# A change to a kernel

A Trainium2 kernel in Tile. Each change is traced through the code before it is run; then its result is given, and at the end why.

## The inputs

From the reference program:

~~~python
D_MODEL = 1024
BATCH = 1
SEQ = 512
DEPTH = 2
HEAD_DIM = 64
N_HEADS = D_MODEL // HEAD_DIM
ATTN_WIDTH = N_HEADS * HEAD_DIM
ATTN_SCALE = HEAD_DIM ** -0.5
N_MIXERS = 4
Q_BLOCK = 128
ROW_CHUNK = 128
REL_BUCKETS = 32
REL_MAX_DIST = 2048
DILATED_PAIRS = ((128, 1), (512, 4), (2048, 16))
SB_CLIP = 60.0
NSA_KV_HEADS = 4
NSA_GROUP = N_HEADS // NSA_KV_HEADS
NSA_KV_WIDTH = NSA_KV_HEADS * HEAD_DIM
NSA_CMP_LEN = 32
NSA_CMP_STRIDE = 16
NSA_CMP_HIDDEN = 256
NSA_SEL_BLOCK = 64
NSA_TOP_N = 16
NSA_WINDOW = 512
MOBA_BLOCK = 256
MOBA_TOP_K = 3
N_EXPERTS = 16
N_GROUPS = 4
EXPERTS_PER_GROUP = N_EXPERTS // N_GROUPS
MOE_TOP_K = 2
D_EXPERT = 256
MOE_BLOCK = 256
DEEPNORM_ALPHA = (2 * DEPTH) ** 0.25
DEEPNORM_BETA = (8 * DEPTH) ** -0.25
LN_EPS = 1e-5
NEG_INF = -1e30
FORCED_SCORE = 1e9
kernel_name = 'hybrid_sparse_attn_grouped_moe_trunk'
~~~

The reference program's inputs, by name, type and shape:

~~~text
x: float32 [1, 512, 1024]
rel_table: float32 [32, 16]
router_w: float32 [1024, 16]
router_b: float32 [16]
ln1_g: float32 [2, 1024]
ln1_b: float32 [2, 1024]
ln2_g: float32 [2, 1024]
ln2_b: float32 [2, 1024]
exp_w_gate: float32 [2, 16, 1024, 256]
exp_w_up: float32 [2, 16, 1024, 256]
exp_w_down: float32 [2, 16, 256, 1024]
dil_w_in: float32 [1, 1024, 9216]
dil_w_out: float32 [1, 1024, 1024]
sb_w_in: float32 [1, 1024, 3072]
sb_w_out: float32 [1, 1024, 1024]
nsa_w_in: float32 [0, 1024, 2608]
nsa_w_out: float32 [0, 1024, 1024]
nsa_cmp_pos_k: float32 [0, 32, 64]
nsa_cmp_w1_k: float32 [0, 2048, 256]
nsa_cmp_w2_k: float32 [0, 256, 64]
nsa_cmp_pos_v: float32 [0, 32, 64]
nsa_cmp_w1_v: float32 [0, 2048, 256]
nsa_cmp_w2_v: float32 [0, 256, 64]
moba_w_in: float32 [0, 1024, 3072]
moba_w_out: float32 [0, 1024, 1024]
~~~

## The kernel

This version passes the check below. Parts that the changes do not touch are left out, as marked.

~~~python
import math
from contextlib import ExitStack
import numpy as np
import concourse.bass as bass
import concourse.tile as tile
from concourse import mybir
from concourse._compat import with_exitstack
from concourse.masks import make_identity
F32 = mybir.dt.float32
F32R = mybir.dt.float32r
BF16 = mybir.dt.bfloat16
I32 = mybir.dt.int32
# ... lines 13 to 16 left out
DRAM = bass.MemoryType.DRAM
P = 128
T = 512
D = 1024
KT = D // P
HD = 64
H = 16
NE = 16
NG = 4
EPG = 4
FE = 256
ALPHA = 4.0 ** 0.25
EPS = 1e-5
SCALE = HD ** -0.5
# ... lines 31 to 36 left out
OVB = T // CAP - 1
# ... lines 38 to 44 left out
def dist_onehot():
    m = np.zeros((BUCKETS + 1, WB), np.float32)
    col = 0
    for width, origin, dil, every in ((W0, 255, 1, 1), (W1, 127, 4, 1), (W1, 127, 4, 4)):
        steps = origin - np.arange(width)
        ok = (steps >= 0) & (steps <= 128) & (steps % every == 0)
        b = np.where(ok, bucket(steps * dil), BUCKETS)
        m[b, col + np.arange(width)] = -1.0
        col += width
# ... lines 54 to 56 left out
def trunk_kernel(ctx, tc, A, out):
    nc = tc.nc
    pe, dve, act, pool, sp = nc.tensor, nc.vector, nc.scalar, nc.gpsimd, nc.sync
    x = A["x"].rearrange("b s d -> (b s) d")
    out = out.rearrange("b s d -> (b s) d")
    def open_pool(stack, name, bufs=1, **kw):
        return stack.enter_context(tc.tile_pool(name=name, bufs=bufs, reuse_waits="tile", **kw))
    const = ctx.enter_context(tc.tile_pool(name="const", bufs=1))
    rawp = ctx.enter_context(tc.tile_pool(name="rawp", bufs=2))
    splp = ctx.enter_context(tc.tile_pool(name="splp", bufs=4))
    xp = ctx.enter_context(tc.tile_pool(name="xp", bufs=1))
    dram = ctx.enter_context(tc.tile_pool(name="dram", bufs=1, space=DRAM))
    psA = ctx.enter_context(tc.tile_pool(name="psA", bufs=2, space=PSUM))
    psB = ctx.enter_context(tc.tile_pool(name="psB", bufs=2, space=PSUM))
    psC = ctx.enter_context(tc.tile_pool(name="psC", bufs=2, space=PSUM))
    psD = ctx.enter_context(tc.tile_pool(name="psD", bufs=2, space=PSUM))
    def bank(pl):
        return pl.tile([P, 512], F32, name="bank")
    tt, ts, stt = dve.tensor_tensor, dve.tensor_scalar, dve.scalar_tensor_tensor
    ident = const.tile([P, P], F32, name="ident")
    make_identity(nc, ident)
    def iota(shape, name, pattern, base=0, cm=0):
        t = const.tile(shape, F32, name=name)
        pool.iota(t, pattern=pattern, base=base, channel_multiplier=cm, allow_small_or_imprecise_dtypes=True)
        return t
    slot = iota([P, P], "slot", [[1, P]])
# ... lines 83 to 85 left out
    first = iota([P, NG], "first", [[-1, NG]], base=NG)
    lower = iota([P, EPG, EPG], "lower", [[1, EPG], [-1, EPG]])
    ts(lower, lower, 0.0, None, op0=ALU.is_gt)
    suffix = const.tile([P, P], F32R, name="suffix")
    ts(suffix, dif, 0.0, None, op0=ALU.is_le)
    ones_r = const.tile([P, P], F32R, name="ones_r")
    ts(ones_r, dif, -1000.0, None, op0=ALU.is_ge)
    before = const.tile([P, P], BF16, name="before")
    ts(before, dif, 0.0, None, op0=ALU.is_gt)
# ... lines 95 to 101 stand in the diff
        act.activation(view(hi), src, AF.Copy, scale=scale)
        if scale == 1.0:
            tt(view(lo), src, view(hi).bitcast(F32), op=ALU.subtract)
        else:
            stt(view(lo), src, scale, view(hi).bitcast(F32), op0=ALU.mult, op1=ALU.subtract)
    def mm3(ps, lh, ll, rh, rl, start, stop, **kw):
        pe.matmul(ps, lhsT=lh, rhs=rh, start=start, stop=False, **kw)
        pe.matmul(ps, lhsT=lh, rhs=rl, start=False, stop=False, **kw)
        pe.matmul(ps, lhsT=ll, rhs=rh, start=False, stop=stop, **kw)
    def cols(w, c0):
        return w[:, c0:c0 + 256].rearrange("(k p) c -> p k c", p=P)
    def by_rows(w):
        return w.rearrange("(k p) c -> p k c", p=P)
    chunks = []
    w_ins = (A["dil_w_in"][0], A["sb_w_in"][0])
    w_outs = (A["dil_w_out"][0], A["sb_w_out"][0])
    for l in range(2):
        for qd in range(4):
            for g in ((1, 2, 0), (0,))[l]:
                for part in range(3):
                    chunks.append((cols(w_ins[l], g * 3 * D + part * D + qd * 256), "a", 0))
        for c in range(4):
            chunks.append((by_rows(w_outs[l][c * 256:(c + 1) * 256, :]), "o", c))
        for e in range(NE):
            for i, name in enumerate(("exp_w_gate", "exp_w_up", "exp_w_down")):
                chunks.append((by_rows(A[name][l, e]), "m", 3 * e + i))
# ... lines 128 to 140 stand in the diff
            raws[at["load"]] = (raw, k)
            at["load"] += 1
    def split_to(n):
        load_to(n)
        while at["split"] < min(n, len(chunks)):
            i = at["split"]
            _, kind, j = chunks[i]
            splits[i] = split_chunk(pools["wo"] if kind == "o" and j >= 2 else splp, *raws.pop(i))
            at["split"] += 1
    def weights(ahead=1):
        i = at["use"]
        n = i + 1
        while n <= i + ahead and n < len(chunks) and chunks[n][1] == chunks[i][1]:
            n += 1
        split_to(n)
        at["use"] += 1
        return splits.pop(i)
    def split_chunk(pl, raw, k):
        halves, kh = [], k // 2
        for i in range(2):
            hi = pl.tile([P, 1024], F32R, name="whi")
            lo = pl.tile([P, 1024], F32R, name="wlo")
            split(hi, lo, raw[:, i * 1024:(i + 1) * 1024])
            halves.append([t.rearrange("p (k c) -> p k c", k=kh) for t in (hi, lo)])
        def get(k, c0, c1):
            h, l = halves[k // kh]
            return h[:, k % kh, c0:c1], l[:, k % kh, c0:c1]
        return get
    def rows_to_T(hi, lo, rows, n):
        for half in range(2):
            ps = bank(psB).rearrange("p (k t) -> p k t", k=4)
            for k in range(4):
                kk = half * 4 + k
                pe.transpose(ps[:, k, :], rows[:, kk * P:(kk + 1) * P], ident)
            split(hi, lo, ps, view=lambda t: t[:, half * 4:half * 4 + 4, n * P:(n + 1) * P])
    def rsqrt(y, v, tmp):
        ts(tmp.bitcast(I32), v.bitcast(I32), 1, None, op0=ALU.logical_shift_right)
        ts(y.bitcast(I32), tmp.bitcast(I32), -1.0, float(0x5F3759DF), op0=ALU.mult, op1=ALU.add)
        for _ in range(3):
            stt(tmp, y, v, y, op0=ALU.mult, op1=ALU.mult)
            ts(tmp, tmp, -0.5, 1.5, op0=ALU.mult, op1=ALU.add)
            tt(y, y, tmp, op=ALU.mult)
    def normalize(pl, dst, r, st, g_b, b_b):
        mv = pl.tile([P, 6], F32, name="ln_mv", bufs=2)
        dve.bn_aggr(mv[:, 0:2], st)
        ts(mv[:, 2:3], mv[:, 1:2], EPS, None, op0=ALU.add)
        rsqrt(mv[:, 3:4], mv[:, 2:3], mv[:, 4:5])
        stt(r, r, mv[:, 0:1], g_b, op0=ALU.subtract, op1=ALU.mult)
        stt(dst, r, mv[:, 3:4], b_b, op0=ALU.mult, op1=ALU.add)
    xTh = xp.tile([P, KT, T], F32R, name="xTh")
    xTl = xp.tile([P, KT, T], F32R, name="xTl")
    with ExitStack() as c:
        rp = open_pool(c, "l0r", 4)
        for n in range(4):
            r = rp.tile([P, D], F32, name="xrow")
            sp.dma_start(r, x[n * P:(n + 1) * P, :])
            rows_to_T(xTh, xTl, r, n)
    rb = const.tile([P, NE], F32, name="rb")
    rwh = const.tile([P, KT, NE], F32R, name="rwh")
    rwl = const.tile([P, KT, NE], F32R, name="rwl")
    def load_router():
        rw = const.tile([P, KT, NE], F32, name="rw")
        act.dma_start(rw, A["router_w"].rearrange("(k p) e -> p k e", p=P))
        act.dma_start(rb, bass.AP(tensor=A["router_b"].tensor, offset=A["router_b"].offset, ap=[[0, P], [1, NE]]))
# ... lines 205 to 211 stand in the diff
                    perm(srcl[:, k, :], far)[:, hs], k == 0, k == KT - 1)
        pss = [bank(psA).rearrange("p (n a) -> p n a", a=P) for _ in range(2 if halves else 0)]
        for half in range(2 if halves else 0):
            for ct in range(2):
                products(pss[ct], ct, slice(2 * half, 2 * half + 2))
        for ct in range(2):
            if not halves:
# ... lines 219 to 225 stand in the diff
                n = n2 * 2 + j
                for k in range(KT):
# ... lines 228 to 233 stand in the diff
        st2 = open_pool(c, "l0st", 2)
        dr2 = c.enter_context(tc.tile_pool(name="l0dr", bufs=2, space=DRAM))
        bias_d = dram.tile([H, P, WB], F32, name="bias_d")
        REP = P // H
        bsb = st2.tile([P, WB], F32, name="bsb", bufs=1)
        with ExitStack() as c3:
            bp = open_pool(c3, "bsetup")
            oh = bp.tile([BUCKETS + 1, WB], F32, name="oh")
            act.dma_start(oh, A["dist_onehot"])
# ... lines 243 to 247 left out
            for h in range(2):
                ps = bank(psC)
                s = slice(h * 448, (h + 1) * 448)
                pe.matmul(ps[:, :448], lhsT=tabx.rearrange("b h r -> b (h r)"), rhs=oh[:, s], start=True, stop=True)
                dve.tensor_copy(bsb[:, s], ps[:, :448])
        def write_bias(i):
            rep = P // REP
            ins = sp.dma_start(bass.AP(tensor=bias_d.tensor, offset=bias_d.offset + 2 * i * WB,
                                       ap=[[rep * WB, P], [WB, 2], [1, WB]]),
                               bsb[:, None, :].to_broadcast([P, 2, WB]))
            tc.keep_in_program_order(ins)
        sm = open_pool(c, "l0s", 2)
        KZ = []
        for i in range(2):
            ks = []
            for ct in range(2):
                kh = kz.tile([P, 2, T], F32R, name=f"kh{i}{ct}")
                kl = kz.tile([P, 2, T], F32R, name=f"kl{i}{ct}")
                for t in (kh, kl):
                    pool.memset(t[64:128, 0, :].bitcast(F32), 0.0)
                    pool.memset(t[0:64, 1, :].bitcast(F32), 0.0)
                ks.append((kh, kl))
# ... lines 270 to 275 stand in the diff
            def k_out(ct, ps):
# ... lines 277 to 288 stand in the diff
            for kb in range(2):
                col = W0 + kb * W1 if far else kb * P
                sp.dma_start(t[:, :, kb, :],
                             bass.AP(tensor=bias_d.tensor, offset=hb + col, ap=[[WB - 1, P], [P * WB, 4], [1, P]]))
            return t
        def attend(far, units, bias, acc, st):
            for pr in range(2):
                vs = slice(pr * P, (pr + 1) * P)
                for b2 in range(2):
                    po = bank(psD).rearrange("p (j h q) -> p j h q", j=2, h=2)
                    for j in range(2):
                        n = b2 * 2 + j
                        qs = slice(n * P, (n + 1) * P)
                        if far:
                            kbs = [(0, units[0], n), (1, units[1], n)]
                        else:
                            kbs = [(1 - i, units[0], n - i) for i in (1, 0) if n - i >= 0]
                        b0 = kbs[0][0]
                        S = bank(psC).rearrange("p (b h k) -> p b h k", b=2, h=2)
                        if far or len(kbs) == 1:
                            for kb, (Q, K, V), kn in kbs:
                                ks = slice(kn * P, (kn + 1) * P)
                                Qh, Ql = Q[pr]
                                Kh, Kl = K[pr]
                                mm3(S[:, kb], Qh[:, qs], Ql[:, qs], Kh[:, :, ks], Kl[:, :, ks], True, True)
                        else:
                            Q, K, V = units[0]
                            Qh, Ql = Q[pr]
                            kv = [t[:, :, (n - 1) * P:(n + 1) * P].rearrange("p h (b k) -> p b h k", b=2) for t in K[pr]]
                            mm3(S, Qh[:, qs], Ql[:, qs], *kv, True, True)
                        sb = sm.tile([P, 2, 2, P], F32, name="Sb")
                        for h in range(2):
                            hh = pr * 2 + h
                            dve.tensor_tensor_reduce(out=sb[:, b0:, h, :], in0=S[:, b0:, h, :], in1=bias[:, hh, b0:, :],
                                                     op0=ALU.add, op1=ALU.min, scale=1.0, scalar=3e38,
                                                     accum_out=st[:, n, hh, 0:1])
                        for h in range(2):
                            hh = pr * 2 + h
                            act.activation(sb[:, b0:, h, :], sb[:, b0:, h, :], AF.Exp, bias=st[:, n, hh, 0:1], scale=-1.0,
                                           accum_out=st[:, n, hh, 1:2])
                        pt = bank(psB).rearrange("p (b h k) -> p b h k", b=2, h=2)
                        for kb in range(b0, 2):
                            for h in range(2):
                                pe.transpose(pt[:, kb, h, :], sb[:, kb, h, :], ident)
                        Ph = sm.tile([P, 2, 2, P], F32R, name="Ph")
                        Pl = sm.tile([P, 2, 2, P], F32R, name="Pl")
                        split(Ph, Pl, pt[:, b0:], view=lambda t: t[:, b0:])
                        for kb, (Q, K, (Vh, Vl)), kn in kbs:
                            mm3(po[:, j], Vh[:, kn, vs], Vl[:, kn, vs], Ph[:, kb], Pl[:, kb], kb == b0, kb == 1)
# ... lines 338 to 343 stand in the diff
            tt(mn, sts[0][:, :, :, 0], sts[1][:, :, :, 0], op=ALU.min)
            for g in range(2):
                tt(f[:, g], mn, sts[g][:, :, :, 0], op=ALU.subtract)
            act.activation(f, f, AF.Exp)
            ds = st2.tile([P, 2, 4, 4], F32, name="ds")
            for g in range(2):
                tt(ds[:, g], f[:, g], sts[g][:, :, :, 1], op=ALU.mult)
            tt(ds[:, 0], ds[:, 0], ds[:, 1], op=ALU.add)
            dve.reciprocal(ds[:, 0], ds[:, 0])
            for g in range(2):
                tt(f[:, g], f[:, g], ds[:, 0], op=ALU.mult)
            for pr in range(2):
                o = OT[:, qd * 2 + pr, :]
                for g in range(2):
                    fb = st2.tile([P, 4, 2, 64], F32, name="fb")
                    pool.tensor_copy(fb, f[:, g, :, 2 * pr:2 * pr + 2][:, :, :, None].to_broadcast([P, 4, 2, 64]))
                    pf = bank(psB)
                    for n in range(4):
# ... lines 362 to 393 stand in the diff
        GR = (((3, 0), (2, 128)), ((1, 0),), ((0, 0),))
        GW = (384, 384, 512)
# ... lines 396 to 411 stand in the diff
            zs, sps = [], []
            for blocks, W in zip(GR, GW):
                ps = bank(psC)
                for kb, o in blocks:
                    ks = slice(kb * P, (kb + 1) * P)
                    mm3(ps[:, o:o + T - kb * P], Kh[rs, ks], Kl[rs, ks], Qh[rs, kb * P:], Ql[rs, kb * P:], True, True)
                z = sm.tile([P, 512], F32, name="z", bufs=6)
                ts(z[:, :W], ps[:, :W], 60.0, -60.0, op0=ALU.min, op1=ALU.max)
                for kb, o in blocks:
                    pool.affine_select(out=z[:, o:o + P], in_=z[:, o:o + P], pattern=[[1, P]], base=0,
                                       channel_multiplier=-1, compare_op=ALU.is_gt, fill=-200.0)
                s = sm.tile([P, 512], F32, name="sp")
                ts(s[:, :W], z[:, :W], 40.0, None, op0=ALU.min)
                act.activation(s[:, :W], s[:, :W], AF.Exp)
                act.activation(s[:, :W], s[:, :W], AF.Ln, bias=1.0)
                tt(s[:, :W], s[:, :W], z[:, :W], op=ALU.max)
                sh = sm.tile([P, 512], F32R, name="sh", bufs=6)
                sl = sm.tile([P, 512], F32R, name="sl", bufs=6)
# ... lines 430 to 435 stand in the diff
                for kb, o in blocks:
                    for src in range(kb, 4):
                        gi, so = where[src]
                        w = T - src * P
                        oo = o + (src - kb) * P
                        for j in range(2):
                            pe.matmul(ps[:, oo:oo + w], lhsT=suffix if src == kb else ones_r, rhs=sps[gi][j][:, so:so + w],
                                      start=src == kb and j == 0, stop=src == 3 and j == 1, skip_group_check=True)
                z = zs[i]
                tt(z[:, :W], z[:, :W], ps[:, :W], op=ALU.subtract)
                act.activation(z[:, :W], z[:, :W], AF.Exp)
                ah = sm.tile([P, 512], F32R, name="ah")
                al = sm.tile([P, 512], F32R, name="al")
                split(ah, al, z[:, :W], view=lambda t: t[:, :W])
                for kb, o in blocks:
                    w = T - kb * P
                    vs = slice(pr * P, (pr + 1) * P)
                    lh = (Vh[:, kb, vs], Vl[:, kb, vs])
                    rh = (ah[:, o:o + w], al[:, o:o + w])
# ... lines 455 to 466 stand in the diff
        pools["wo"] = wo
        g_b = bcast_row(pl, "g_b", A["ln1_g"][l], D)
        b_b = bcast_row(pl, "b_b", A["ln1_b"][l], D)
        OTh = xp.tile([P, KT, T], F32R, name="OTh", tag="xTh")
        OTl = xp.tile([P, KT, T], F32R, name="OTl", tag="xTl")
        split_to(at["use"] + 4)
        w = [weights(0) for _ in range(4)]
        for k in range(KT):
# ... lines 475 to 481 stand in the diff
                pss[n] = [bank(psD if n % 2 else psA) for _ in range(2)]
            s = slice(n * P, (n + 1) * P)
            for half in range(2):
                for k in ks:
                    mm3(pss[n][half], OTh[:, k, s], OTl[:, k, s], *w[k // 2](k % 2, half * 512, half * 512 + 512),
                        k == 0, k == KT - 1)
        rt = Router(c, l, kp)
        products(0, range(6))
        products(1, range(6))
        for n in range(4):
            products(n, range(6, KT) if n < 2 else range(KT))
            xr = pl.tile([P, D], F32, name="xr", bufs=2)
            sp.dma_start(xr, x_src[n * P:(n + 1) * P, :])
            st = pl.tile([P, 2, 6], F32, name="ln_st", bufs=2)
            for half in range(2):
                hs = slice(half * 512, half * 512 + 512)
                stt(x1[:, n, hs], xr[:, hs], ALPHA, pss[n][half], op0=ALU.mult, op1=ALU.add)
                dve.bn_stats(st[:, half, :], x1[:, n, hs])
            normalize(pl, x1[:, n, :], x1[:, n, :], st, g_b, b_b)
            sp.dma_start(x1_d[n * P:(n + 1) * P, :], x1[:, n, :])
            rt.tile(n, x1[:, n, :])
        rt.finish()
        return x1, x1_d, rt
    class Router:
        def __init__(self, c, l, kp):
            self.kp, self.rp = kp, open_pool(c, f"rp{l}", 2)
# ... lines 508 to 512 left out
        def tile(self, n, x1):
            kp, rp = self.kp, self.rp
            Xh = rp.tile([P, KT, P], F32R, name="rXh")
            Xl = rp.tile([P, KT, P], F32R, name="rXl")
            rows_to_T(Xh, Xl, x1, 0)
            pl_ = bank(psC)
            for k in range(KT):
                mm3(pl_[:NE, :P], rwh[:, k, :], rwl[:, k, :], Xh[:, k, :], Xl[:, k, :], k == 0, k == KT - 1)
# ... lines 521 to 527 left out
            tt(bs.rearrange("p g e -> p (g e)"), sc, rb, op=ALU.add)
            pairs = rp.tile([P, NG, 6], F32, name="pairs")
            tt(pairs[:, :, 0:3], bs[:, :, 0:3], bs[:, :, 1:4], op=ALU.add)
            tt(pairs[:, :, 3:4], bs[:, :, 0:1], bs[:, :, 3:4], op=ALU.add)
            tt(pairs[:, :, 4:6], bs[:, :, 0:2], bs[:, :, 2:4], op=ALU.add)
# ... lines 533 to 536 left out
            stt(bg[:, 0:NG], gs[:, 0:NG], gs[:, NG:NG + 1], first, op0=ALU.is_ge, op1=ALU.mult)
# ... lines 538 to 546 left out
            tt(eq, eq, lower[:, None].to_broadcast(full), op=ALU.mult)
            tt(gt, gt, eq, op=ALU.add)
            rank = rp.tile([P, NG, EPG], F32, name="rank")
            dve.tensor_reduce(rank, gt, axis=AX.X, op=ALU.add)
# ... lines 551 to 565 left out
        def slots(self, off, kp):
            ps = bank(psC)
            for n in range(4):
                for c in range(2):
                    ph = kp.tile([P, P], F32R, name=f"ph{n}{c}")
                    if off:
                        ts(ph, slot, float(off), self.posc[:, n, c:c + 1], op0=ALU.add, op1=ALU.is_equal)
                    else:
                        ts(ph, slot, self.posc[:, n, c:c + 1], None, op0=ALU.is_equal)
                    pe.matmul(ps[:, :NE], lhsT=ph, rhs=self.sels[:, n, c], start=n + c == 0, stop=n + c == 4)
            idx = kp.tile([P, NE], I32, name=f"idx{off}")
            dve.tensor_copy(idx, ps[:, :NE])
            return idx
        def finish(self):
            kp, rp = self.kp, self.rp
            self.idx = self.slots(0, kp)
# ... lines 582 to 588 left out
        def gating(self):
            kp = self.kp
            gates = kp.tile([P, 4, 2], F32, name="gates")
# ... lines 592 to 597 left out
            far = kp.tile([P, 4, 2], F32, name="far")
            sel8 = self.sel.rearrange("p n c e -> p (n c) e")
            w8 = w.rearrange("p n c e -> p (n c) e")
            tt(w, self.sel, self.sc[:, :, None, :].to_broadcast([P, 4, 2, NE]), op=ALU.mult)
            dve.tensor_reduce(gates.rearrange("p n c -> p (n c)"), w8, axis=AX.X, op=ALU.add)
            tt(w8, sel8, row0[:, None, :].to_broadcast([P, 8, NE]), op=ALU.mult)
            dve.tensor_reduce(base.rearrange("p n c -> p (n c)"), w8, axis=AX.X, op=ALU.add)
            tt(fit[:, :, 0], gates[:, :, 0], gates[:, :, 1], op=ALU.add)
            dve.reciprocal(fit[:, :, 1], fit[:, :, 0])
            tt(gates, gates, fit[:, :, 1:2].to_broadcast([P, 4, 2]), op=ALU.mult)
            stt(fit, self.posc, CAP - 1.0, base, op0=ALU.min, op1=ALU.add)
            dve.tensor_copy(rows, fit)
            ts(far, self.posc, float(CAP), None, op0=ALU.is_ge)
            stt(fit, base, float(OVB), self.posc, op0=ALU.mult, op1=ALU.add)
            stt(fit, fit, -float(CAP), far, op0=ALU.add, op1=ALU.mult)
            dve.tensor_copy(rows_ov, fit)
            tt(gates_ov, gates, far, op=ALU.mult)
            tt(gates, gates, gates_ov, op=ALU.subtract)
            return (rows, gates), (rows_ov, gates_ov)
    def gather(dst, src_d, col):
        pool.indirect_dma_start(out=dst, out_offset=None, in_=src_d[:, :],
                                in_offset=bass.IndirectOffsetOnAxis(ap=col, axis=0))
    def expert(mp, Xg, Xh, Xl, Y, w, y_dst):
        wg, wu, wd = w
        rows_to_T(Xh, Xl, Xg, 0)
        gu = bank(psA).rearrange("p (i f) -> p i f", i=2)
        for i, wx in enumerate((wg, wu)):
            wx = wx()
            for k in range(KT):
                mm3(gu[:, i], Xh[:, k, :], Xl[:, k, :], *wx(k, 0, FE), k == 0, k == KT - 1)
        sg = mp.tile([P, FE], F32, name="sg")
        act.activation(sg, gu[:, 0], AF.Silu)
        hs = mp.tile([P, FE], F32, name="hs")
        tt(hs, sg, gu[:, 1], op=ALU.mult)
        pt = bank(psC).rearrange("p (k t) -> p k t", t=P)[:, 0:2]
        for k in range(2):
            pe.transpose(pt[:, k, :], hs[:, k * P:(k + 1) * P], ident)
        hh = mp.tile([P, 2, P], F32R, name="hh")
        hl = mp.tile([P, 2, P], F32R, name="hl")
        split(hh, hl, pt)
        wd = wd()
        for c in range(2):
            ps = bank(psD)
            for k in range(2):
# ... lines 642 to 658 stand in the diff
            idxs = [rt.slots(j * CAP, rt.kp) for j in range(1, OVB + 1)]
            with tc.For_i(0, NE, 1) as e:
                for j in range(OVB):
                    def w(name):
                        src = A[name][l, bass.ds(e, 1)].rearrange("o (k p) c -> p (o k) c", p=P)
                        raw = mp.tile([P, 2048], F32, name="raw", bufs=1)
                        sp.dma_start(raw.rearrange("p (k c) -> p k c", k=src.shape[1]), src)
# ... lines 666 to 684 stand in the diff
            if STOP == f"x1{l}":
                sp.dma_start(out.rearrange("(n p) d -> p n d", p=P), x1)
                return
# ... lines 688 to 706 stand in the diff
            with ExitStack() as c2:
                cp = open_pool(c2, f"cp{l}", 2)
                g_b = bcast_row(cp, "g_b", A["ln2_g"][l], D)
                b_b = bcast_row(cp, "b_b", A["ln2_b"][l], D)
# ... lines 711 to 717 stand in the diff
                        hs = slice(half * 512, half * 512 + 512)
                        stt(r[:, hs], x1[:, n, hs], ALPHA, y[:, hs], op0=ALU.mult, op1=ALU.add)
                        dve.bn_stats(st[:, half, :], r[:, hs])
                    normalize(cp, r, r, st, g_b, b_b)
                    done(n, r)
    def layer(l, attend, xT, x_src, done):
        OT = xp.tile([P, KT, T], F32, name="OT", tag="big")
        with ExitStack() as c:
            attend(c, *xT, OT)
        post(l, OT, x_src, done)
    STOP = A.get("stop")
    x2_d = dram.tile([T, D], F32, name="x2_d")
    nxt = []
    def done0(n, r):
        if STOP == "x2":
            sp.dma_start(out[n * P:(n + 1) * P, :], r)
            return
        sp.dma_start(x2_d[n * P:(n + 1) * P, :], r)
        if not nxt:
            nxt.extend(xp.tile([P, KT, T], F32R, name=f"xT{s}") for s in "hl")
        rows_to_T(*nxt, r, n)
    layer(0, attention0, (xTh, xTl), x, done0)
# ... lines 740 to 742 left out
    layer(1, attention1, nxt, x2_d, lambda n, r: sp.dma_start(out[n * P:(n + 1) * P, :], r))
_INS = ["x", "rel_table", "router_w", "router_b", "ln1_g", "ln1_b", "ln2_g", "ln2_b", "exp_w_gate", "exp_w_up",
        "exp_w_down", "dil_w_in", "dil_w_out", "sb_w_in", "sb_w_out"]
def kernel(**inputs):
    import concourse.bacc as bacc
    from concourse.bass_utils import run_bass_kernel_spmd
# ... lines 749 to 751 left out
    A = {name: nc.dram_tensor(name, a.shape, mybir.dt.from_np(a.dtype), kind="ExternalInput").ap()
         for name, a in arrays.items()}
    out = nc.dram_tensor("out", (1, T, D), F32, kind="ExternalOutput").ap()
# ... lines 755 to 758 left out
~~~

## The check

Each version is built for the chip and then run in the instruction-level simulator with its race detector on. The run must end, and the outputs must be finite and agree with the reference within bounds. A version can fail by a data race, a semaphore race, a deadlock, NaN or inf, wrong values, a read of memory that it has not written, or a refusal by the build. The simulator fills memory that was never written with NaN and refuses most reads of bytes that still belong to an earlier tile. Tile gives a tile its slot at its first write; tiles of one tag take their slots in the order in which the code first writes them, while other ready work may be reordered; a deadlock over slots is found when the kernel is built.

## Change 1, to the kernel above

~~~diff
--- before.py
+++ after.py
@@ -95,7 +95,7 @@
     ones_b = const.tile([P, P], BF16, name="ones_b")
     ts(ones_b, dif, -1000.0, None, op0=ALU.is_ge)
     def bcast_row(pl, name, ap1d, n):
-        t = pl.tile([P, n], F32, name=name)
+        t = pl.tile([P, n], F32, name=name, bufs=1)
         sp.dma_start(t, bass.AP(tensor=ap1d.tensor, offset=ap1d.offset, ap=[[0, P], [1, n]]))
         return t
     def split(hi, lo, src, scale=1.0, view=lambda t: t):
@@ -128,13 +128,16 @@
     raws, splits = {}, {}
     at = {"load": 0, "split": 0, "use": 0}
     pools = {}
-    RM1, RM2 = 4, 7
+    RM = (2, 4, 4, 3)
     def load_to(n):
         while at["load"] < min(n, len(chunks)):
             src, kind, j = chunks[at["load"]]
             pl = rawp
-            if kind == "m" and j % (2 + RM1 + RM2) >= 2:
-                pl = pools["rm1" if j % (2 + RM1 + RM2) < 2 + RM1 else "rm2"]
+            if kind == "m":
+                j, ring = j % sum(RM), 0
+                while j >= RM[ring]:
+                    j, ring = j - RM[ring], ring + 1
+                pl = pools["rm", ring] if ring else rawp
             k = src.shape[1]
             raw = pl.tile([P, 2048], F32, name="raw")
             sp.dma_start(raw.rearrange("p (k c) -> p k c", k=k), src)
@@ -205,7 +208,8 @@
         split(rwh, rwl, rw)
     def perm(t, far):
         return t.rearrange("p (a r) -> p r a", r=4) if far else t.rearrange("p (n a) -> p n a", a=P)
-    def project_T(w, srch, srcl, far, out_, halves=False):
+    def project_T(srch, srcl, far, out_, halves=False):
+        w = weights()
         def products(ps, ct, hs):
             for k in range(KT):
                 mm3(ps[:, hs], *w(k, ct * P, (ct + 1) * P), perm(srch[:, k, :], far)[:, hs],
@@ -219,7 +223,9 @@
                 pss.append(bank(psA).rearrange("p (n a) -> p n a", a=P))
                 products(pss[ct], ct, slice(0, 4))
             out_(ct, pss[ct].rearrange("p n a -> p (n a)"))
-    def project_V(w, srch, srcl, far, Vh, Vl):
+            yield
+    def project_V(srch, srcl, far, Vh, Vl):
+        w = weights()
         for n2 in range(2):
             ps = bank(psA).rearrange("p (j c) -> p j c", j=2)
             for j in range(2):
@@ -228,6 +234,21 @@
                     mm3(ps[:, j, :], perm(srch[:, k, :], far)[:, n, :], perm(srcl[:, k, :], far)[:, n, :],
                         *w(k, 0, 256), k == 0, k == KT - 1)
             split(Vh, Vl, ps, view=lambda t: t[:, n2 * 2:n2 * 2 + 2, :])
+            yield
+    def interleave(a, b):
+        done = 0
+        for i, f in enumerate(a):
+            f()
+            while done < (i + 1) * len(b) // len(a):
+                b[done]()
+                done += 1
+        for f in b[done:]:
+            f()
+    def steps(gen, n):
+        def last():
+            for _ in gen:
+                pass
+        return [lambda: next(gen)] * (n - 1) + [last]
     def attention0(c, xTh, xTl, OT):
         qk = open_pool(c, "l0qk", 2)
         kz = open_pool(c, "l0kz")
@@ -270,6 +291,7 @@
             KZ.append(ks)
         def project(far, u):
             Q, K = [], KZ[u % 2]
+            V = (qk.tile([P, 4, 256], F32R, name="Vh"), qk.tile([P, 4, 256], F32R, name="Vl"))
             def q_out(ct, ps):
                 Q.append((qk.tile([P, T], F32R, name=f"Qh{ct}"), qk.tile([P, T], F32R, name=f"Ql{ct}")))
                 split(*Q[ct], ps, scale=-SCALE)
@@ -277,12 +299,11 @@
                 for h in range(2):
                     s = slice(64 * h, 64 * h + 64)
                     split(*K[ct], ps[s], view=lambda t: t[s, h, :])
-            project_T(weights(), xTh, xTl, far, q_out, u == 0)
-            project_T(weights(), xTh, xTl, far, k_out)
-            Vh = qk.tile([P, 4, 256], F32R, name="Vh")
-            Vl = qk.tile([P, 4, 256], F32R, name="Vl")
-            project_V(weights(), xTh, xTl, far, Vh, Vl)
-            return Q, K, (Vh, Vl)
+            def gen():
+                yield from project_T(xTh, xTl, far, q_out, u == 0)
+                yield from project_T(xTh, xTl, far, k_out)
+                yield from project_V(xTh, xTl, far, *V)
+            return (Q, K, V), steps(gen(), 6)
         def load_bias(qd, far):
             t = st2.tile([P, 4, 2, P], F32, name=f"bias{far}", bufs=1)
             hb = bias_d.offset + qd * 4 * P * WB + 127
@@ -338,6 +359,7 @@
                     for h in range(2):
                         s = slice(64 * h, 64 * h + 64)
                         act.activation(perm(acc[s, pr, :], far)[:, 2 * b2:2 * b2 + 2, :], po[s, :, h, :], AF.Copy)
+                    yield
         def merge(qd, accs, sts):
             f = st2.tile([P, 2, 4, 4], F32, name="f")
             mn = st2.tile([P, 4, 4], F32, name="mn")
@@ -362,32 +384,47 @@
                         pe.transpose(pf[:, n * P:(n + 1) * P], fb[:, n].rearrange("p h d -> p (h d)"), ident)
                     tt(accs[g][:, pr, :], accs[g][:, pr, :], pf, op=ALU.mult)
                 tt(o, accs[0][:, pr, :], accs[1][:, pr, :], op=ALU.add)
+        def far_out(st):
+            sd = dr2.tile([T, 8], F32, name="sd")
+            pool.dma_start(bass.AP(tensor=sd.tensor, offset=sd.offset, ap=[[32, P], [1, 32]]),
+                           st.rearrange("p n h s -> p (n h s)"))
+            sn = st2.tile([P, 4, 4, 2], F32, name="stn")
+            pool.dma_start(sn.rearrange("p n h s -> p n (h s)"),
+                           bass.AP(tensor=sd.tensor, offset=sd.offset, ap=[[8, P], [1024, 4], [1, 8]]))
+            return sn
+        def attention(far, qd, units):
+            bias = load_bias(qd, far)
+            acc = st2.tile([P, 2, T], F32, name=f"acc{far}", bufs=1)
+            st = st2.tile([P, 4, 4, 2], F32, name=f"st{far}")
+            return acc, st, steps(attend(far, units, bias, acc, st), 4)
+        d1, s1 = project(1, 0)
+        for i, f in enumerate(s1):
+            f()
+            if 1 <= i < 5:
+                write_bias(i - 1)
         for qd in range(4):
-            u = qd * 3
-            sts, accs = [], []
-            for far in (1, 0):
-                units = []
-                for i in range(1 + far):
-                    units.append(project(far, u + (0 if far else 2) + i))
-                    if qd == 0 and far:
-                        for j in range(4):
-                            write_bias(i * 4 + j)
-                if qd == 0 and far:
-                    load_router()
-                bias = load_bias(qd, far)
-                acc = st2.tile([P, 2, T], F32, name=f"acc{far}", bufs=1)
-                st = st2.tile([P, 4, 4, 2], F32, name=f"st{far}")
-                attend(far, units, bias, acc, st)
-                if far:
-                    sd = dr2.tile([T, 8], F32, name="sd")
-                    pool.dma_start(bass.AP(tensor=sd.tensor, offset=sd.offset, ap=[[32, P], [1, 32]]),
-                                   st.rearrange("p n h s -> p (n h s)"))
-                    st = st2.tile([P, 4, 4, 2], F32, name="stn")
-                    pool.dma_start(st.rearrange("p n h s -> p n (h s)"),
-                                   bass.AP(tensor=sd.tensor, offset=sd.offset, ap=[[8, P], [1024, 4], [1, 8]]))
-                accs.append(acc)
-                sts.append(st)
-            merge(qd, accs, sts)
+            d2, s2 = project(1, 3 * qd + 1)
+            if qd == 0:
+                for i, f in enumerate(s2):
+                    f()
+                    if i < 4:
+                        write_bias(i + 4)
+                load_router()
+            else:
+                for f in s2:
+                    f()
+            facc, fst, fa = attention(1, qd, [d1, d2])
+            d0, s0 = project(0, 3 * qd + 2)
+            interleave(s0, fa)
+            fst = far_out(fst)
+            nacc, nst, na = attention(0, qd, [d0])
+            if qd < 3:
+                d1, s1 = project(1, 3 * qd + 3)
+                interleave(s1, na)
+            else:
+                for f in na:
+                    f()
+            merge(qd, (facc, nacc), (fst, nst))
     def attention1(c, xTh, xTl, OT):
         qk = open_pool(c, "l1qk", 2)
         sm = open_pool(c, "l1s", 2)
@@ -396,16 +433,16 @@
         where = {kb: (i, o) for i, blocks in enumerate(GR) for kb, o in blocks}
         def project(qd):
             QK = ([], [])
-            for part in range(2):
-                def o(ct, ps):
-                    t = tuple(qk.tile([P, T], F32R, name=f"qk{part}{ct}{s}") for s in "hl")
-                    split(*t, ps, scale=1.0 if part else SCALE)
-                    QK[part].append(t)
-                project_T(weights(), xTh, xTl, 0, o, qd == 0 and part == 0)
-            Vh = qk.tile([P, 4, 256], F32R, name="Vh")
-            Vl = qk.tile([P, 4, 256], F32R, name="Vl")
-            project_V(weights(), xTh, xTl, 0, Vh, Vl)
-            return *QK, (Vh, Vl)
+            V = (qk.tile([P, 4, 256], F32R, name="Vh"), qk.tile([P, 4, 256], F32R, name="Vl"))
+            def gen():
+                for part in range(2):
+                    def o(ct, ps):
+                        t = tuple(qk.tile([P, T], F32R, name=f"qk{part}{ct}{s}") for s in "hl")
+                        split(*t, ps, scale=1.0 if part else SCALE)
+                        QK[part].append(t)
+                    yield from project_T(xTh, xTl, 0, o, qd == 0 and part == 0)
+                yield from project_V(xTh, xTl, 0, *V)
+            return (*QK, V), steps(gen(), 6)
         def head(Q, K, V, pr, h, dst):
             rs = slice(64 * h, 64 * h + 64)
             (Qh, Ql), (Kh, Kl), (Vh, Vl) = Q[pr], K[pr], V
@@ -430,6 +467,7 @@
                 split(sh, sl, s[:, :W], view=lambda t: t[:, :W])
                 zs.append(z)
                 sps.append((sh, sl))
+                yield
             po = bank(psD)
             for i, (blocks, W) in enumerate(zip(GR, GW)):
                 ps = bank(psB)
@@ -455,12 +493,20 @@
                     for j, (a, b) in enumerate(((0, 0), (0, 1), (1, 0))):
                         pe.matmul(po[:, kb * P:], lhsT=lh[a], rhs=rh[b], start=kb == 3 and j == 0,
                                   stop=kb == 0 and j == 2, skip_group_check=True)
+                yield
             act.activation(dst[rs], po[rs], AF.Copy)
+        data, ss = project(0)
+        for f in ss:
+            f()
         for qd in range(4):
-            Q, K, V = project(qd)
-            for pr in range(2):
-                for h in range(2):
-                    head(Q, K, V, pr, h, OT[:, qd * 2 + pr, :])
+            hs = [steps(head(*data, pr, h, OT[:, qd * 2 + pr, :]), 6) for pr in range(2) for h in range(2)]
+            order = hs[0][:3]
+            for i in range(4):
+                for j in range(3):
+                    order += hs[i][3 + j:4 + j] + (hs[i + 1][j:j + 1] if i < 3 else [])
+            nxt_ = project(qd + 1) if qd < 3 else (None, [])
+            interleave(order, nxt_[1])
+            data = nxt_[0]
     def out_proj(c, l, OT, x_src, kp):
         pl = open_pool(c, f"op{l}")
         wo = open_pool(c, f"wo{l}", 4)
@@ -475,7 +521,7 @@
             split(OTh, OTl, OT[:, k, :], view=lambda t: t[:, k, :])
         x1 = xp.tile([P, 4, D], F32, name="x1", tag="big")
         x1_d = dram.tile([T, D], F32, name=f"x1_d{l}")
-        load_to(at["load"] + 2 + RM1)
+        load_to(at["load"] + RM[0] + RM[1])
         pss = {}
         def products(n, ks):
             if n not in pss:
@@ -642,17 +688,14 @@
                 mm3(ps, hh[:, k, :], hl[:, k, :], *wd(k, c * 512, (c + 1) * 512), k == 0, k == 1)
             act.activation(Y[:, c * 512:(c + 1) * 512], ps, AF.Copy)
         act.dma_start(y_dst, Y)
-    def combine(cp, n, rg, Y_d):
+    def combine(y0, y1, n, rg, Y_d):
         rows, gates = rg
-        ys = []
-        for j in range(2):
-            y = cp.tile([P, D], F32, name=f"y{j}")
+        for j, y in enumerate((y0, y1)):
             gather(y, Y_d, rows[:, n, j:j + 1])
-            ys.append(y)
-        act.activation(ys[0], ys[0], AF.Copy, scale=gates[:, n, 0:1])
-        stt(ys[1], ys[1], gates[:, n, 1:2], ys[0], op0=ALU.mult, op1=ALU.add)
-        return ys[1]
-    def overflow(l, x1, x1_d, rt, rg_ov):
+        act.activation(y0, y0, AF.Copy, scale=gates[:, n, 0:1])
+        stt(y1, y1, gates[:, n, 1:2], y0, op0=ALU.mult, op1=ALU.add)
+        return y1
+    def overflow(l, x1, x1_d, rt, rg_ov, GY, XX):
         with ExitStack() as c:
             mp = open_pool(c, f"ov{l}", 2)
             Y_o = dram.tile([NE * OVB * CAP, D], F32, name=f"Y_o{l}")
@@ -666,19 +709,15 @@
                         return split_chunk(mp, raw, src.shape[1])
                     col = mp.tile([P, 1], I32, name="ovcol")
                     dve.tensor_copy(col, idxs[j][:, bass.ds(e, 1)])
-                    Xg = mp.tile([P, D], F32, name="Xg", bufs=1)
-                    gather(Xg, x1_d, col)
-                    Xh = mp.tile([P, KT, P], F32R, name="Xh", bufs=1)
-                    Xl = mp.tile([P, KT, P], F32R, name="Xl", bufs=1)
-                    Y = mp.tile([P, D], F32, name="Y", bufs=1)
-                    expert(mp, Xg, Xh, Xl, Y, [lambda nm=nm: w(nm) for nm in ("exp_w_gate", "exp_w_up", "exp_w_down")],
+                    gather(GY[:, 1], x1_d, col)
+                    expert(mp, GY[:, 1], XX[:, 1, 0], XX[:, 1, 1], GY[:, 3], [lambda nm=nm: w(nm) for nm in ("exp_w_gate", "exp_w_up", "exp_w_down")],
                            Y_o[bass.ds(e * (OVB * CAP) + j * CAP, CAP), :])
             for n in range(4):
-                y = combine(mp, n, rg_ov, Y_o)
+                y = combine(GY[:, 1], GY[:, 3], n, rg_ov, Y_o)
                 stt(x1[:, n, :], y, 1.0 / ALPHA, x1[:, n, :], op0=ALU.mult, op1=ALU.add)
     def post(l, OT, x_src, done):
         with ExitStack() as c:
-            pools["rm1"] = open_pool(c, f"rm1{l}", RM1)
+            pools["rm", 1] = open_pool(c, f"rm1{l}", RM[1])
             kp = open_pool(c, f"kp{l}")
             with ExitStack() as c2:
                 x1, x1_d, rt = out_proj(c2, l, OT, x_src, kp)
@@ -688,19 +727,20 @@
             Y_d = dram.tile([NE * CAP, D], F32, name=f"Y_d{l}")
             XX = xp.tile([P, 2, 2, KT, P], F32R, name="XX", tag="xTh")
             GY = xp.tile([P, 4, D], F32, name="GY", tag="xTl")
-            for e in range(2):
-                gather(GY[:, e], x1_d, rt.idx[:, e:e + 1])
+            pools["rm", 2] = open_pool(c, f"rm2{l}", RM[2])
+            load_to(at["load"] + RM[2])
+            gather(GY[:, 0], x1_d, rt.idx[:, 0:1])
             rg, rg_ov = rt.gating()
             split_to(at["use"] + 2)
             rv = nc.values_load(rt.most[0:1, 0:1], min_val=0, max_val=T)
             with tc.If(rv > CAP):
-                overflow(l, x1, x1_d, rt, rg_ov)
+                overflow(l, x1, x1_d, rt, rg_ov, GY, XX)
             with ExitStack() as c2:
-                pools["rm2"] = open_pool(c2, f"rm2{l}", RM2)
+                pools["rm", 3] = open_pool(c2, f"rm3{l}", RM[3])
                 mp = open_pool(c2, f"mp{l}", 2)
                 for e in range(NE):
                     b = e % 2
-                    if e >= 2:
+                    if e:
                         gather(GY[:, b], x1_d, rt.idx[:, e:e + 1])
                     expert(mp, GY[:, b], XX[:, b, 0], XX[:, b, 1], GY[:, 2 + b], [weights] * 3,
                            Y_d[e * CAP:(e + 1) * CAP, :])
@@ -711,7 +751,7 @@
                 if l == 0:
                     split_to(at["use"] + 1)
                 for n in range(4):
-                    y = combine(cp, n, rg, Y_d)
+                    y = combine(cp.tile([P, D], F32, name="y0"), cp.tile([P, D], F32, name="y1"), n, rg, Y_d)
                     r = cp.tile([P, D], F32, name="r2")
                     st = cp.tile([P, 2, 6], F32, name="ln_st")
                     for half in range(2):
~~~

### Trace

1. The diff, hunk by hunk.
   - `bcast_row` tiles get `bufs=1`.
   - `RM1, RM2` become `RM = (2, 4, 4, 3)`: raw weight rings in `rawp`, `rm1`, `rm2`, `rm3`.
   - `project_T` and `project_V` call `weights()` themselves and become generators over `psA` banks.
   - `interleave` and `steps` are new.
   - Layer 0 `project(far, u)` returns `(Q, K, V)` plus six steps. Its Q and V come from `qk`, its K from `KZ[u % 2]`.
   - `attend` yields after each `(pr, b2)`. `far_out` and `attention` are split off, and the `qd` loop interleaves projection with attention.
   - Layer 1 `project` and `head` become generators, and four heads are interleaved.
   - `out_proj` preloads `RM[0] + RM[1]`.
   - `combine` takes its two tiles as arguments. `overflow` uses `GY` rows 1 and 3 and `XX` row 1.
   - `post` opens `rm2` earlier and gathers only expert 0 ahead.

2. Raw rings. Is each pool open when a chunk wants it?
   - The period is 2+4+4+3 = 13, as before (2+4+7).
   - Chunks j=0,1 go to `rawp`, 2..5 to `rm1`, 6..9 to `rm2`, 10..12 to `rm3`; j=13 is back in `rawp`, and the last, j=47, has 47 % 13 = 8, so `rm2`.
   - `load_to(at["load"] + RM[0] + RM[1])` takes six chunks while `rm1` is open, and the next call takes four with `rm2` open.
   - `split_to(at["use"] + 2)` needs only loaded chunks, and j=10 is reached inside the expert loop after `rm3` opens. This closes.

3. Generator step counts. Does any step run past the end of its generator?
   - `project_T` yields twice, is run twice, and `project_V` yields twice: six yields.
   - `steps(gen(), 6)` gives five `next` calls and a draining `last`, so the sixth body still runs.
   - `attend` yields four times and is given 4. `head` yields three times in each of two loops and is given 6. These match.

4. Weight order. `chunks` lists groups `(1, 2, 0)` with three parts each. Calls to `weights()` occur for units 0, 1, 2, 3 and so on, since only one projection generator runs at a time. The order agrees.

5. The first trip of layer 0, `qd = 0`.
   - `d1` is `project(1, 0)`, so its K is `KZ[0]`. `d2` is `project(1, 1)`, so its K is `KZ[1]`.
   - `fa` attends with `units = [d1, d2]`.
   - `d0, s0 = project(0, 2)` has K = `KZ[2 % 2]` = `KZ[0]`, and `interleave(s0, fa)` runs the two together.
   - `KZ` is still built by `for i in range(2)` from `kz`, one buffer, so `d0` and `d1` name the same K tiles.

6. The interleave by hand, with len(a)=6 and len(b)=4.
   - i=0: `s0[0]` (Q ct 0); 1*4//6 = 0, so no attention step.
   - i=1: `s0[1]` (Q ct 1); 8//6 = 1, so `fa[0]` (pr 0, b2 0).
   - i=2: `s0[2]` (K ct 0); 12//6 = 2, so `fa[1]` (pr 0, b2 1).
   - i=3: `s0[3]` (K ct 1); 16//6 = 2, none.
   - i=4: 20//6 = 3, `fa[2]`. i=5: `fa[3]`.
   - So `split(*K[ct], ps[s], view=lambda t: t[s, h, :])` in `s0[2]` overwrites `KZ[0][0]` before `fa[1]` is traced. `fa[1]` then reads `Kh, Kl = K[pr]` of `units[0]` for n=2,3, and Tile records that read as depending on the new write. If the kernel ran, those far scores would use the near group's keys.

7. Can it be scheduled at all? The slots involved:
   - `qk` has 2 buffers. `Qh0` and `Ql0` of units 0 and 1 hold both. The third `Qh0`, written by the split of `s0[0]`, needs unit 0's `Qh0` released.
   - Unit 0's `Qh0` is read for pr=0 in `fa[0]` and in `fa[1]`, so its release needs `fa[1]`.
   - `fa[1]` reads `KZ[0][0]`, so it needs the K ct 0 split of `s0[2]`.
   - That split reads a `psA` bank written by K's matmuls. `psA` has 2 buffers under one tag. With `halves` false for u=2, `s0[0]` takes one bank, `s0[1]` the other and `s0[2]` the third tile, which needs one of the two back.
   - The first bank's readers are the two ops of the Q ct 0 split, `act.activation(view(hi), src, ...)` and the `stt`. They write the third `Qh0` and `Ql0`.
   - The chain returns to its start: Q split ct 0, unit 0's Q release, `fa[1]`, K write ct 0, third `psA` bank, Q split ct 0.

8. Can reordering break this cycle? `fa[0]` can move ahead, since it is traced before the K write and reads old K. `fa[1]` cannot, because its read follows that write in traced order. The `psA` tiles of one tag are first written in code order, so K cannot take a bank ahead of the two Q tiles, which hold both, and no other tag serves Q. Units 0 and 1 have to stay live through `fa`. The cycle holds for any order of the ready work.

9. A middle trip. With qd=1, `d1` is u=3 (`KZ[1]`), `d2` is u=4 (`KZ[0]`) and `d0` is u=5 (`KZ[1]`), which collides with `d1` again. The other interleave, `s1` with `na`, pairs u=3 (`KZ[1]`) with u=2 (`KZ[0]`), which do not share K.

10. Remaining places, briefly.
   - `overflow` writes `GY[:, 1]` before expert 1's gather, which now comes inside the loop at `if e:`; `GY[:, 0]` is left alone there.
   - `write_bias` indices are 0..3 from i=1..4 in the first projection and 4..7 in the second, so all eight are written before `load_bias`.
   - The SBUF total cannot be formed from the printed lines. The four `rm2` slots (8 KiB each) now live beside `ov`, which loses four 4 KiB tiles.

11. Weighing. The K collision would by itself give finite wrong values. Before any value exists, the Q slot, the `psA` bank and the read of `KZ[0][0]` wait on each other on every order, which the slot scheduler should meet when the kernel is built. The forecast is a deadlock, with wrong values as the second possibility.

Verdict before the run: it deadlocks (chance of passing: 3 in 100).

### Result

The version deadlocked.

~~~text
DeadlockException: Deadlock detected!
Tile bias1_2043 (needed by I-2044, InstDMACopy from kernel.py::312) is waiting for a slot of tag 'bias1' (without tag= or offset=, a tile's tag is its name) of pool 'l0st' (bufs=1); all of that tag's slots are held by bias1_810.
Tile bias0_2530 (needed by I-2531, InstDMACopy from kernel.py::312) is waiting for a slot of tag 'bias0' (without tag= or offset=, a tile's tag is its name) of pool 'l0st' (bufs=1); all of that tag's slots are held by bias0_1297.
Tile Qh0_852 (needed by I-854, InstActivation from kernel.py::102) is waiting for a slot of tag 'Qh0' (without tag= or offset=, a tile's tag is its name) of pool 'l0qk' (bufs=2); all of that tag's slots are held by Qh0_359, Qh0_588.
Tile Qh1_881 (needed by I-883, InstActivation from kernel.py::102) is waiting for a slot of tag 'Qh1' (without tag= or offset=, a tile's tag is its name) of pool 'l0qk' (bufs=2); all of that tag's slots are held by Qh1_363, Qh1_618.
Tile whi_1069 (needed by I-1071, InstActivation from kernel.py::102) is waiting for a slot of tag 'whi' (without tag= or offset=, a tile's tag is its name) of pool 'splp' (bufs=4); all of that tag's slots are held by whi_819, whi_823, whi_944, whi_948.
Tile bank_952 (needed by I-953, InstMatmult from kernel.py::108) is waiting for a slot of tag 'bank' (without tag= or offset=, a tile's tag is its name) of pool 'psA' (bufs=2); all of that tag's slots are held by bank_827, bank_856.
Tile raw_1418 (needed by I-1419, InstDMACopy from kernel.py::143) is waiting for a slot of tag 'raw' (without tag= or offset=, a tile's tag is its name) of pool 'rawp' (bufs=2); all of that tag's slots are held by raw_1067, raw_1304.
If the tiles on a line above must be live at the same time, raise bufs= for their tag or give some of them another tag.
  line 795, in kernel: with tile.TileContext(nc) as tc:
~~~

## Trying a fix

Steps 7 and 8 found this cycle: Qh0_852 waits on held Qh0_359 and Qh0_588, bank_952 on bank_827 and bank_856 in psA. A repair must trace `fa[1]` before `s0[2]` and `fa[3]` before `s0[3]`; a third K set likely overfills SBUF, costing 16 KiB per partition.

~~~diff
--- before.py
+++ after.py
@@ -416,5 +416,6 @@
             facc, fst, fa = attention(1, qd, [d1, d2])
             d0, s0 = project(0, 3 * qd + 2)
-            interleave(s0, fa)
+            for f in (s0[0], fa[0], s0[1], fa[1], s0[2], fa[2], fa[3], *s0[3:]):
+                f()
             fst = far_out(fst)
             nacc, nst, na = attention(0, qd, [d0])
~~~

Every far read of a K tile now precedes its overwrite in the trace, so `fa` needs nothing from `s0`, and the Q and V slots can be released. The other interleave uses different K sets, and no allocation grows. The remaining risk is a fault the build stopped short of: the layer 1 head order, or `XX`, whose first write now falls inside `overflow`. The slot counts in layer 1 close, so a pass is likelier. Chance of passing: 82 in 100.

The patched version passed the check.

The run passed, in the simulator and not on a chip. It cures the fault: the order of the traced work changes and no check is loosened. What it gives up is the tracing of K ct 1 and V among the far attention steps, since `s0[3:]` now follows `fa[3]`. "A repair must trace" is too strong: a third K set, picked by `u % 3` where `KZ[u % 2]` stands, would also remove the collision, though with its 16 KiB per partition it likely overfills SBUF as the other tiles stand.

## Why change 1 failed

The rule that decides the case is the one in the check above: a slot is granted at first write, in code order within a tag. A slot stays held until every access to its tile is done, and a read waits for the write of its bytes that was traced last before it. The message shows which tiles hold the slots. Before the change, unit 2's `project` was called after the far `attend`, so its K write came after every far read of the shared tile.

On a chip. The build stops while the instructions are being ordered, so no program exists and nothing reaches a chip.

The trace in hindsight. Steps 5 to 8 decided it, and they recount correctly. Step 10 is false in one count: `ov`, "which loses four 4 KiB tiles", also loses `y0` and `y1` at two buffers each, so eight 4 KiB slots, 32 KiB. The finite wrong values of step 11 were not run, since the build stopped first. The overwritten-key fault named in steps 6 and 11 is absent from the patched version, where unit 2's K ct 0 is traced after `fa[1]` and its K ct 1 after `fa[3]`. The space doubt in step 10 is settled: the patched version, with the same allocations, was built and passed. The pair u=3 with u=2 that step 9 gives for `s1` with `na` belongs to `qd` = 0; with `qd` = 1 it is u=6 (`KZ[0]`) with u=5 (`KZ[1]`), which share no K either. Step 9's later trips ran there too, in the new order.

To carry over. When two pieces of work are interleaved, list the tiles that both use, and check that each overwrite is traced after the last read of the old data. Then follow the SBUF slots and PSUM banks that each piece waits for, and look for a ring through such a read.
